# A change to a kernel

A Trainium2 kernel in Tile for eight cores. Each change is traced through the code before it is run; then its result is given, and at the end why.

## The inputs

From the reference program:

~~~python
D_MODEL = 1024
BATCH = 1
SEQ = 2048
DEPTH = 1
N_MIXERS = 2
EPS = 1e-6
ATT_Q_HEADS = 16
ATT_KV_HEADS = 4
ATT_GROUP = ATT_Q_HEADS // ATT_KV_HEADS
ATT_HEAD_DIM = 64
WINDOW = 128
ATT_BLOCK = 128
REL_BUCKETS = 32
REL_MAX_DIST = 128
RET_HEADS = 4
RET_QK_DIM = D_MODEL // RET_HEADS
RET_V_DIM = 2 * RET_QK_DIM
RET_CHUNK = 128
ROPE_BASE = 10000.0
FFN_HIDDEN = -(-8 * D_MODEL // (3 * 256)) * 256
kernel_name = 'hybrid_swa_sink_retention_encoder'
_drawn_inputs = setup_float32
def setup_float32(seed: int = 0) -> dict:
    key = jax.random.key(0)
    ks = jax.random.split(key, 20)
    D = D_MODEL
    n_att = (DEPTH + N_MIXERS - 1) // N_MIXERS
    n_ret = DEPTH // N_MIXERS
    f32 = jnp.float32
    def w(k, shape, fan_in, scale=1.0):
        return jax.random.normal(k, shape, f32) * (scale * fan_in ** -0.5)
    att_qkv_w = (ATT_Q_HEADS + 2 * ATT_KV_HEADS) * ATT_HEAD_DIM
    ret_in_w = 2 * RET_HEADS * RET_QK_DIM + 2 * RET_HEADS * RET_V_DIM
    gam = 1.0 - np.exp(np.linspace(math.log(1 / 32), math.log(1 / 512), RET_HEADS))
    base_logit = jnp.asarray(np.log(gam / (1.0 - gam)), f32)
    return {
        'x': jax.random.normal(ks[0], (BATCH, SEQ, D), f32),
        'c': jax.random.normal(ks[1], (BATCH, D), f32),
        'rel_bias': jax.random.normal(ks[2], (REL_BUCKETS, ATT_Q_HEADS), f32) * 0.5,
        'att_w_qkv': w(ks[3], (n_att, D, att_qkv_w), D),
        'att_w_o': w(ks[4], (n_att, ATT_Q_HEADS * ATT_HEAD_DIM, D), ATT_Q_HEADS * ATT_HEAD_DIM),
        'att_sink': jax.random.normal(ks[5], (n_att, ATT_Q_HEADS), f32),
        'ret_w_in': w(ks[6], (n_ret, D, ret_in_w), D),
        'ret_w_o': w(ks[7], (n_ret, RET_HEADS * RET_V_DIM, D), RET_HEADS * RET_V_DIM),
        'ret_decay_fwd': base_logit[None] + 0.1 * jax.random.normal(ks[8], (n_ret, RET_HEADS), f32),
        'ret_decay_bwd': base_logit[None] + 0.1 * jax.random.normal(ks[9], (n_ret, RET_HEADS), f32),
        'ada_w': w(ks[10], (DEPTH, D, 6 * D), D, 0.5),
        'ada_b': 0.02 * jax.random.normal(ks[11], (DEPTH, 6 * D), f32),
        'mix_norm_pre': 1.0 + 0.05 * jax.random.normal(ks[12], (DEPTH, D), f32),
        'mix_norm_post': 1.0 + 0.05 * jax.random.normal(ks[13], (DEPTH, D), f32),
        'ffn_norm_pre': 1.0 + 0.05 * jax.random.normal(ks[14], (DEPTH, D), f32),
        'ffn_norm_post': 1.0 + 0.05 * jax.random.normal(ks[15], (DEPTH, D), f32),
        'ffn_w_in': w(ks[16], (DEPTH, D, 2 * FFN_HIDDEN), D),
        'ffn_w_out': w(ks[17], (DEPTH, FFN_HIDDEN, D), FFN_HIDDEN),
    }
def setup_float32(seed=0):
    import zlib
    import numpy as np
    out = dict(_drawn_inputs(seed))
    spreads = {}
    factors = {'att_sink': 8.0,
     'mix_norm_pre': 4.959,
     'mix_norm_post': 3.444,
     'ffn_norm_pre': 3.089,
     'ffn_norm_post': 4.093}
    for name, (base, spread) in spreads.items():
        noise = np.random.default_rng([zlib.crc32(name.encode()), seed]).standard_normal(out[name].shape)
        drawn = base * np.exp(spread * noise) if base else spread * noise
        out[name] = __import__('jax').numpy.asarray(drawn.astype(out[name].dtype))
    for name, factor in factors.items():
        out[name] = (out[name] * factor).astype(out[name].dtype)
    return out
def setup_inputs():
    return {k: jnp.asarray(v).astype(jnp.bfloat16) for k, v in setup_float32(0).items()}
~~~

## The kernel

This version passes the check below.

~~~python
import math
from contextlib import ExitStack
import ml_dtypes
import numpy as np
import concourse.bass as bass
from concourse import mybir
from concourse.libnrt import (
    PhysicalAddress,
    get_dma_mask_from_physical,
    logical_to_physical_core_id,
)
from concourse.libnrt import TRN2_NUM_CORES_PER_NODE as NODE
F32 = mybir.dt.float32
BF16 = mybir.dt.bfloat16
F16 = mybir.dt.float16
ALU = mybir.AluOpType
ACTF = mybir.ActivationFunctionType
GROUPS = [list(range(8))]
NEG = -1e30
def input_shard_spec():
    return {}
def _chip(arm):
    me = arm.logical % 8
    return me, [logical_to_physical_core_id(arm.logical - me + r, arm.node_id_4, trn_type="TRN2") for r in range(8)]
def _engines(mask):
    return bin(mask).count("1")
def _bucket_table():
    t = np.zeros((33, 512), np.float32)
    for r in range(512):
        rel = r - 255
        n = abs(rel)
        nb, max_exact = 16, 8
        nf = np.float32(max(n, 1))
        large = max_exact + int(
            np.float32(np.log(nf / np.float32(max_exact))) / np.float32(math.log(128 / max_exact)) * np.float32(nb - max_exact)
        )
        large = min(large, nb - 1)
        t[(nb if rel > 0 else 0) + (n if n < max_exact else large), r] = 1.0
        if n > 128:
            t[32, r] = NEG
    return t
def kernel(tc, ins, outs):
    nc = tc.nc
    x = ins["x"][0]
    out = outs[0][0]
    wqkv = ins["att_w_qkv"][0]
    wo = ins["att_w_o"][0]
    adaw = ins["ada_w"][0]
    win = ins["ffn_w_in"][0]
    wout = ins["ffn_w_out"][0]
    onehot_d = nc.inline_tensor(_bucket_table().astype(ml_dtypes.bfloat16), name="bucket_onehot")
    edge = np.zeros((8, 2), np.float32)
    edge[0, 0] = 8 * NEG
    edge[7, 1] = 8 * NEG
    edge_d = nc.inline_tensor(edge, name="edge_mask")
    ident_d = nc.inline_tensor(np.eye(128, dtype=np.float32), name="ident128")
    pick = np.zeros((8, 4, 128), np.float32)
    for i, r in enumerate((0, 1, 6, 7)):
        pick[r, i, :] = 1.0
    sel_d = nc.inline_tensor(pick, name="gate_rows")
    ones_d = nc.inline_tensor(np.ones((4, 512), ml_dtypes.bfloat16), name="ones")
    pid = nc.partition_id()
    with ExitStack() as es:
        const = es.enter_context(tc.sbuf_pool(name="const", bufs=1))
        wpool = es.enter_context(tc.sbuf_pool(name="wts", bufs=13))
        act = es.enter_context(tc.sbuf_pool(name="act", bufs=1))
        work = es.enter_context(tc.sbuf_pool(name="work", bufs=2))
        dram = es.enter_context(tc.tile_pool(name="dram", bufs=1, space=bass.MemoryType.DRAM))
        psS = es.enter_context(tc.psum_pool(name="psS", bufs=3))
        psT = es.enter_context(tc.psum_pool(name="psT", bufs=2))
        psG = es.enter_context(tc.psum_pool(name="psG", bufs=3))
        E = mybir.EngineType
        order = es.enter_context(ExitStack())
        order.enter_context(tc.manual_schedule(engines={E.PE, E.DVE, E.Activation, E.Pool, E.SP}))
        def b2k(name, dt=BF16):
            return work.tile([128, 1024], dt, name=name, tag="b2k", bufs=5)
        def wtile(name):
            return wpool.tile([128, 4096], BF16, name=name, tag="w")
        aw1 = wtile("aw1")[:, 0:2048].rearrange("p (j n) -> p j n", j=8)
        nc.sync.dma_start(
            out=aw1, in_=adaw[:, bass.ds(pid * 256, 256)].rearrange("(p j) n -> p j n", j=8)
        )
        c_sb = const.tile([128, 8], BF16, name="c_sb")
        nc.scalar.dma_start(out=c_sb[:], in_=ins["c"][0].rearrange("(p j) -> p j", j=8))
        qT = act.tile([128, 4, 2, 2, 256], F16, name="qT")
        rb = const.tile([33, 16], BF16, name="rb")
        nc.vector.memset(rb[32:33, :], 1.0)
        zero = work.tile([128, 384], BF16, name="pts", bufs=3)
        nc.vector.memset(zero[:], 0.0)
        nc.scalar.dma_start(out=rb[0:32, :], in_=ins["rel_bias"][:, :])
        oh = const.tile([33, 512], BF16, name="oh")
        nc.scalar.dma_start(out=oh[:], in_=onehot_d[:, :])
        ident_f = const.tile([128, 128], F32, name="ident_f")
        nc.scalar.dma_start(out=ident_f[:], in_=ident_d[:, :])
        nc.vector.memset(qT[64:128, :, 0, :, :], 0.0)
        nc.vector.memset(qT[0:64, :, 1, :, :], 0.0)
        xs = act.tile([128, 2, 1024], BF16, name="xs")
        nc.sync.dma_start(
            out=xs[:], in_=x[bass.ds(pid * 256, 256), :].rearrange("(t p) d -> p t d", p=128)
        )
        wkv = wtile("wkv")
        wkv_v = wkv[:].rearrange("p (k n) -> p k n", k=8)
        nc.sync.dma_start(
            out=wkv_v[:, :, 0:256], in_=wqkv[:, 1024:1280].rearrange("(k p) n -> p k n", p=128)
        )
        nrow = const.tile([16, 128], BF16, name="nrow")
        nc.scalar.dma_start(out=nrow[0:8, :], in_=ins["mix_norm_pre"][0].rearrange("(k p) -> k p", p=128))
        nc.scalar.dma_start(out=nrow[8:16, :], in_=ins["ffn_norm_pre"][0].rearrange("(k p) -> k p", p=128))
        ab1 = const.tile([1, 256], BF16, name="ab1")
        nc.sync.dma_start(out=ab1[:], in_=ins["ada_b"][0:1, bass.ds(pid * 256, 256)])
        nrd = dram.tile([8, 512], BF16, name="nrd")
        nc.gpsimd.dma_start(out=nrd[0:2, :], in_=ins["mix_norm_post"][0].rearrange("(r n) -> r n", r=2))
        nc.gpsimd.dma_start(out=nrd[2:6, :], in_=ones_d[:, :])
        nc.gpsimd.dma_start(out=nrd[6:8, :], in_=ins["ffn_norm_post"][0].rearrange("(r n) -> r n", r=2))
        one = const.tile([1, 1], F16, name="one")
        nc.vector.memset(one[:], 1.0)
        def keep_warm(n):
            w = psS.tile([128, 384], F32, name="warm", tag="s")
            for _ in range(n):
                nc.tensor.matmul(w[:, 0:256], zero[:, 0:128], zero[:, 0:256], start=True, stop=True)
        mhalf = const.tile([128, 1], F32, name="mhalf")
        nc.vector.memset(mhalf[:], -0.5)
        rx_v = []
        def rstd_of(ssq, name):
            r = work.tile([128, 1], F32, name=name, tag="rstd", bufs=8)
            v = work.tile([128, 1], F32, name=name + "v", tag="rstd", bufs=8)
            nc.vector.tensor_scalar(v[:], ssq, 1024 * 1e-6, None, ALU.add)
            rx_v.append(nc.gpsimd.tensor_tensor(r[:], v[:], mhalf[:], ALU.pow))
            return r
        bvs = const.tile([128, 2, 4, 8], BF16, name="bvs")
        bvd = dram.tile([2, 512, 8], BF16, name="bvd")
        keep_warm(7)
        bvp = psG.tile([128, 4, 16], F32, name="bvp", tag="g")
        for j in range(4):
            nc.tensor.matmul(bvp[:, j, :], oh[:, j * 128 : (j + 1) * 128], rb[:], start=True, stop=True)
        nc.vector.tensor_scalar(bvs[:].rearrange("p t j h -> p j t h"), bvp[:].rearrange("p j (t h) -> p j t h", t=2), 8.0, None, ALU.mult)
        keep_warm(13)
        nc.scalar.dma_start(out=bvd[:].rearrange("t (j p) h -> p t j h", p=128), in_=bvs[:])
        m1s = work.tile([1, 256], F32, name="m1s", tag="f2k", bufs=2)
        m1 = const.tile([8, 256], F32, name="m1")
        with tc.collective(replica_groups=GROUPS, shared_outs=[m1[:]], sems=1) as cc:
            edge_sb = const.tile([128, 2], F32, name="edge_sb")
            nc.gpsimd.dma_start(
                out=edge_sb[:], in_=edge_d[bass.ds(pid, 1), :].rearrange("o n -> (o n)").partition_broadcast(128)
            )
            sink_b = const.tile([128, 16], BF16, name="sink_b")
            nc.gpsimd.dma_start(out=sink_b[:], in_=ins["att_sink"][0].partition_broadcast(128))
            th = const.tile([128, 8], F32, name="th")
            nc.scalar.activation(th[:], c_sb[:], ACTF.Tanh, scale=0.5)
            cu = const.tile([128, 8], F32, name="cu")
            nc.vector.scalar_tensor_tensor(cu[:], th[:], 1.0, c_sb[:], ALU.add, ALU.mult)
            cact = const.tile([128, 8], F16, name="cact")
            nc.vector.tensor_scalar(cact[:], cu[:], 0.5, None, ALU.mult)
            ident16 = const.tile([128, 128], F16, name="ident16")
            m1p = psG.tile([128, 512], F32, name="m1p", tag="g")
            for j in range(8):
                nc.tensor.matmul(m1p[0:1, 0:256], cact[:, j : j + 1], aw1[:, j, :], start=j == 0, stop=False)
            nc.tensor.matmul(m1p[0:1, 0:256], one[:], ab1[:], start=False, stop=True)
            keep_warm(9)
            nc.vector.tensor_copy(ident16[:], ident_f[:])
            ssq = [work.tile([128, 1], F32, name="ssq", bufs=8) for _ in range(2)]
            nc.scalar.activation(b2k("junk")[:], xs[:, 0, :], ACTF.Square, accum_out=ssq[0][:])
            nc.vector.tensor_tensor_reduce(
                b2k("junk")[:], xs[:, 1, :], xs[:, 1, :], 1.0, 0.0, ALU.mult, ALU.add, ssq[1][:]
            )
            m1s_copy = nc.vector.tensor_copy(m1s[:], m1p[0:1, 0:256])
            rx = [rstd_of(ssq[t][:], "rx") for t in range(2)]
            (recv,) = cc.sems
            inc = cc.remote_dma_broadcast_einops(m1[:], m1s[:], remote_sem=recv, repeat="R p f -> S (R p) f")
            cc.wait_inc(recv, inc, acquire=[m1[:]])
        sync_dep = mybir.DependencyInfo(mybir.DependencyClass.Sync, mybir.DependencyReason.DATA)
        bulk = []
        after = []
        def load(out_, in_, mb):
            d = nc.sync.dma_start(out=out_, in_=in_)
            if after:
                tc.add_manual_dep(d.ins, after.pop().ins.name, sync_dep)
            depth = 0.0
            for prev, size in reversed(bulk):
                depth += size
                if depth >= 1.0:
                    tc.add_manual_dep(d.ins, prev.ins.name, sync_dep)
                    break
            bulk.append((d, mb))
        wq = [wtile(f"wq{i}")[:].rearrange("p (k c) -> p k c", k=8) for i in range(2)]
        def load_columns(dst, n, c0):
            load(dst[:, :, n * 256 : (n + 1) * 256], wqkv[:, c0 : c0 + 256].rearrange("(k p) n -> p k n", p=128), 0.5)
        bias = act.tile([128, 5, 2, 128, 8], BF16, name="bias")
        def load_bias(i, j0, t):
            toep = bass.AP(bvd[:].tensor, bvd[:].offset + (t * 512 + j0) * 8, [[8, 128], [1, 1024]])
            load(bias[:, i, t], toep.rearrange("p (k h) -> p k h", h=8), 0.25)
        aw2 = wtile("aw2")[:].rearrange("p (j n) -> p j n", j=8)
        def load_aw2(i):
            load(
                aw2[:, :, i * 256 : (i + 1) * 256],
                adaw[:, bass.ds(pid * 512 + 2048 + i * 256, 256)].rearrange("(p j) n -> p j n", j=8),
                0.5,
            )
        load_columns(wq[0], 0, 0)
        after.append(rx_v[1])
        load_bias(3, 0, 0)
        load_columns(wkv_v, 1, 1280)
        load_bias(1, 256, 0)
        load_bias(2, 128, 0)
        hT = act.tile([128, 8, 256], F16, name="hT", tag="hg0")
        xns = []
        for t in range(2):
            xns.append(b2k("xn", F16))
            nc.vector.tensor_scalar(xns[t][:], xs[:, t, :], rx[t][:], 32.0, ALU.mult, ALU.mult)
        ident = const.tile([128, 128], BF16, name="ident")
        nc.vector.tensor_copy(ident[:], ident_f[:])
        for t in range(2):
            tp = psT.tile([128, 8, 128], F16, name="tp", tag="t")
            for k in range(8):
                nc.tensor.transpose(tp[:, k, :], xns[t][:, k * 128 : (k + 1) * 128], ident16[:])
            dst = hT[:, :, (1 - t) * 128 : (2 - t) * 128]
            if t == 0:
                nc.vector.tensor_copy(dst, tp[:])
            else:
                nc.scalar.copy(dst, tp[:])
        nps = psG.tile([128, 16], BF16, name="nps", tag="g")
        nc.tensor.transpose(nps[:], nrow[:], ident[0:16, 0:16])
        ncol = const.tile([128, 16], F32, name="ncol")
        nc.vector.tensor_copy(ncol[:], nps[:])
        m2s = work.tile([1, 512], F32, name="m2s", tag="f2k", bufs=2)
        def ada2_half(i):
            m2p = psG.tile([128, 512], F32, name="m2p", tag="g")
            for j in range(8):
                nc.tensor.matmul(
                    m2p[0:1, 0:256], cact[:, j : j + 1], aw2[:, j, i * 256 : (i + 1) * 256], start=j == 0, stop=False
                )
                if j == 3:
                    yield
            sl = slice(i * 256, (i + 1) * 256)
            nc.tensor.matmul(m2p[0:1, 0:256], one[:], ab2[:, sl], start=False, stop=True)
            nc.vector.tensor_tensor(m2s[:, sl], m2p[0:1, 0:256], nr[:, sl], ALU.mult)
            yield
        t1 = psG.tile([128, 2, 8], F32, name="t1", tag="g")
        for h in range(2):
            nc.tensor.transpose(t1[:, h, :], m1[:, h * 128 : (h + 1) * 128], ident_f[0:8, 0:8])
        keep_warm(6)
        sh1 = const.tile([128, 8], F32, name="sh1")
        a1 = const.tile([128, 8], F32, name="a1")
        nc.vector.tensor_copy(sh1[:].rearrange("p (r h) -> p r h", h=2), t1[:, :, 0:4].rearrange("p h r -> p r h"))
        nc.vector.scalar_tensor_tensor(
            a1[:].rearrange("p (r h) -> p r h", h=2),
            t1[:, :, 4:8].rearrange("p h r -> p r h"),
            1.0,
            ncol[:, 0:8].rearrange("p (r h) -> p r h", h=2),
            ALU.add,
            ALU.mult,
        )
        for k in range(8):
            if k in (2, 5):
                nc.scalar.activation(
                    hT[:, k, :], hT[:, k, :], ACTF.Identity, bias=sh1[:, k : k + 1], scale=a1[:, k : k + 1]
                )
            else:
                nc.vector.tensor_scalar(
                    hT[:, k, :], hT[:, k, :], a1[:, k : k + 1], sh1[:, k : k + 1], ALU.mult, ALU.add
                )
        flip = const.tile([128, 128], BF16, name="flip")
        nc.vector.tensor_copy(flip[:], ident_f[:, ::-1])
        nsink = const.tile([128, 16], F32, name="nsink")
        nc.vector.tensor_scalar(nsink[:], sink_b[:], -1.0, None, ALU.mult)
        kT = act.tile([128, 4, 4, 128], F16, name="kT")
        vv = act.tile([128, 4, 256], F16, name="vv")
        for pr in range(2):
            ps = psG.tile([128, 256], F32, name="psk", tag="g")
            for k in range(8):
                nc.tensor.matmul(
                    ps[:], wkv_v[:, k, pr * 128 : (pr + 1) * 128], hT[:, k, :], start=k == 0, stop=k == 7
                )
            for n in range(2):
                src = ps[n * 64 : n * 64 + 64, :].rearrange("p (t n) -> p t n", t=2)
                for half in (slice(0, 64), slice(64, 128)):
                    if pr == 0:
                        k_copy = nc.vector.tensor_copy(kT[half, 1:3, pr * 2 + n, :], src)
                    else:
                        k_copy = nc.scalar.copy(kT[half, 1:3, pr * 2 + n, :], src)
        after.append(k_copy)
        def q_proj(n):
            ps = psG.tile([128, 2, 256], F32, name="psq", tag="g")
            w = wq[n // 2]
            for u in range(2):
                c0 = (n % 2) * 256 + u * 128
                for k in range(8):
                    nc.tensor.matmul(ps[:, u, :], w[:, k, c0 : c0 + 128], hT[:, k, :], start=k == 0, stop=k == 7)
                    if k % 4 == 3 and (u, k) != (1, 7):
                        yield
            nc.vector.tensor_copy(qT[0:64, n, 0, :, :], ps[0:64, :, ::-1])
            nc.scalar.copy(qT[64:128, n, 1, :, :], ps[64:128, :, ::-1])
            yield
        for _ in q_proj(0):
            pass
        nc.vector.tensor_scalar(bias[:, 0, 0], bias[:, 3, 0], edge_sb[:, 0:1], None, ALU.add)
        for u in range(2):
            ps = psG.tile([128, 256], F32, name="psv", tag="g")
            for k in range(8):
                nc.tensor.matmul(
                    ps[:],
                    hT[:, k, u * 128 : (u + 1) * 128],
                    wkv_v[:, k, 256:512],
                    start=k == 0,
                    stop=k == 7,
                )
            nc.scalar.copy(vv[:, 1 + u, :], ps[:])
        load_columns(wq[0], 1, 256)
        load_columns(wq[1], 0, 512)
        for i, j0 in ((3, 0), (1, 256), (2, 128)):
            load_bias(i, j0, 1)
        load_columns(wq[1], 1, 768)
        for i in range(2):
            load_aw2(i)
        sel = const.tile([8, 4, 128], F32, name="sel")
        nc.sync.dma_start(out=sel[:], in_=sel_d[:, :, :])
        ab2 = const.tile([1, 512], BF16, name="ab2")
        nc.sync.dma_start(out=ab2[:], in_=ins["ada_b"][0:1, bass.ds(pid * 512 + 2048, 512)])
        nr = const.tile([1, 512], BF16, name="nr")
        nc.sync.dma_start(out=nr[:], in_=nrd[bass.ds(pid, 1), :])
        wot = []
        for i in range(2):
            t = wtile(f"wo{i}")
            for k in range(2):
                r0 = i * 512 + k * 256
                load(
                    t[:, k * 2048 : (k + 1) * 2048].rearrange("p (k n) -> p k n", k=2),
                    wo[r0 : r0 + 256, :].rearrange("(k p) n -> p k n", p=128),
                    0.5,
                )
            wot.append(t)
        with tc.collective(
            replica_groups=GROUPS,
            shared_outs=[t[:, d] for t in (kT, vv) for d in (0, 3)],
            sems=4,
            alternate_barrier_sems=True,
        ) as cc:
            for arm in tc.SwitchCoreId([mybir.EngineType.Pool], n=512):
                me, phys = _chip(arm)
                prev, here, nxt = phys[(me + 7) % 8], phys[me], phys[(me + 1) % 8]
                for t, i0 in ((kT, 0), (vv, 2)):
                    for src, dst, to, i in ((1, 0, nxt, 0), (2, 3, prev, 1)):
                        pa = PhysicalAddress.from_phys(to)
                        cc.remote_dma(
                            t[:, dst],
                            t[:, src],
                            remote_sem=cc.sems[i0 + i],
                            pid=pa.pnc,
                            routing_id=pa.rid,
                            dma_engine_mask=get_dma_mask_from_physical(here, to),
                        )
                    for dst, frm, i in ((0, prev, 0), (3, nxt, 1)):
                        cc.wait_inc(
                            cc.sems[i0 + i], _engines(get_dma_mask_from_physical(frm, here)), acquire=[t[:, dst]]
                        )
        for i, j, e in ((0, 3, 0), (4, 1, 1)):
            nc.gpsimd.tensor_scalar(bias[:, i, 1], bias[:, j, 1], edge_sb[:, e : e + 1], None, ALU.add)
        nc.gpsimd.tensor_scalar(bias[:, 4, 0], bias[:, 1, 0], edge_sb[:, 1:2], None, ALU.add)
        wit, wut = [None] * 11, []
        def load_ffn():
            for f in range(11):
                t = wtile(f"wi{f}")
                v = t[:].rearrange("p (k s n) -> p k s n", k=8, s=2)
                for s in range(2):
                    c0 = s * 2816 + f * 256
                    load(v[:, :, s, :], win[:, c0 : c0 + 256].rearrange("(k p) n -> p k n", p=128), 0.5)
                wit[f] = t
            for i in range(6):
                n = 4 if i < 5 else 2
                t = wtile(f"wu{i}")
                for k in range(n // 2):
                    r0 = i * 512 + k * 256
                    load(
                        t[:, k * 2048 : (k + 1) * 2048].rearrange("p (k n) -> p k n", k=2),
                        wout[r0 : r0 + 256, :].rearrange("(k p) n -> p k n", p=128),
                        0.5,
                    )
                wut.append(t)
        m2 = const.tile([8, 512], F32, name="m2")
        sh2 = const.tile([128, 8], F32, name="sh2")
        a2 = const.tile([128, 8], F32, name="a2")
        G = [act.tile([128, 1024], F32, name=f"G{i}") for i in range(2)]
        def ada2_send():
            for i in range(2):
                yield from ada2_half(i)
            with tc.collective(replica_groups=GROUPS, shared_outs=[m2[:]], sems=1) as cc:
                (recv,) = cc.sems
                inc = cc.remote_dma_broadcast_einops(m2[:], m2s[:], remote_sem=recv, repeat="R p f -> S (R p) f")
                cc.wait_inc(recv, inc, acquire=[m2[:]])
            yield
        def ada2_use():
            for i in range(4):
                ps = psG.tile([128, 512], F32, name="psg", tag="g")
                nc.tensor.matmul(ps[:], sel[:, i, :], m2[:], start=True, stop=True)
                nc.scalar.mul(G[i // 2][:, (i % 2) * 512 : (i % 2) * 512 + 512], ps[:], 32.0)
                yield
        def ada2_columns():
            t2 = psG.tile([128, 4, 8], F32, name="t2", tag="g")
            for q in range(4):
                nc.tensor.transpose(t2[:, q, :], m2[:, q * 128 : (q + 1) * 128], ident_f[0:8, 0:8])
            nc.vector.tensor_copy(
                sh2[:].rearrange("p (r q) -> p r q", q=4), t2[:, :, 2:4].rearrange("p q r -> p r q")
            )
            nc.vector.scalar_tensor_tensor(
                a2[:].rearrange("p (r q) -> p r q", q=4),
                t2[:, :, 4:6].rearrange("p q r -> p r q"),
                1.0,
                ncol[:, 8:16].rearrange("p (r q) -> p r q", q=4),
                ALU.add,
                ALU.mult,
            )
        aT = [act.tile([128, 8, 128], BF16, name=f"aT{b}", tag=f"ah{b}") for b in range(2)]
        def attention(b):
            nmax = work.tile([128, 16], F32, name="nmax")
            ssum = work.tile([128, 16], F32, name="ssum")
            an = b2k("an")[:].rearrange("p (h d) -> p h d", h=16)
            ps, ptss, pvs, ess = {}, {}, {}, {}
            def scores(i):
                h, n = i, i // 4
                s = psS.tile([128, 384], F32, name="s", tag="s")
                nc.tensor.matmul(
                    s[:].rearrange("p (j k) -> p j k", j=3),
                    qT[:, n, i % 2, i % 4 // 2, b * 128 : (b + 1) * 128],
                    kT[:, b : b + 3, n, :],
                    start=True,
                    stop=True,
                )
                nc.vector.tensor_tensor_reduce(
                    s[:].rearrange("p (j k) -> p j k", j=3),
                    s[:].rearrange("p (j k) -> p j k", j=3),
                    bias[:, 2 * b : 2 * b + 3, h // 8, :, h % 8],
                    -0.125,
                    nsink[:, h : h + 1],
                    ALU.add,
                    ALU.min,
                    nmax[:, h : h + 1],
                )
                p = work.tile([128, 384], BF16, name="p", bufs=5)
                nc.scalar.activation(
                    p[:], s[:], ACTF.Exp, bias=nmax[:, h : h + 1], scale=-1.0, accum_out=ssum[:, h : h + 1]
                )
                ps[i] = p
            def turn(i):
                p = ps.pop(i)
                pt = psT.tile([128, 3, 128], BF16, name="pt", tag="t")
                for j in range(3):
                    nc.tensor.transpose(pt[:, j, :], p[:, j * 128 : (j + 1) * 128], ident[:])
                pts = work.tile([128, 3, 128], BF16, name="pts", bufs=3)
                if i % 2 == 0:
                    nc.vector.tensor_copy(pts[:], pt[:])
                else:
                    nc.scalar.copy(pts[:], pt[:])
                ptss[i] = pts
            def sinks(pr):
                hs = slice(pr * 8, pr * 8 + 8)
                ess[pr] = work.tile([128, 8], F32, name="es")
                nc.vector.tensor_tensor(ess[pr][:], nmax[:, hs], nsink[:, hs], ALU.subtract)
                nc.scalar.activation(ess[pr][:], ess[pr][:], ACTF.Exp)
            def weigh(i):
                pr, d0 = i // 8, i // 4 * 64
                if i % 8 == 0:
                    pvs[pr] = psG.tile([128, 8, 64], F32, name="pv", tag="g")
                pts = ptss.pop(i)
                for j in range(3):
                    nc.tensor.matmul(
                        pvs[pr][:, i % 8, :],
                        pts[:, j, :],
                        vv[:, b + j, d0 : d0 + 64],
                        start=j == 0,
                        stop=j == 2,
                    )
                if i % 8 == 7:
                    hs = slice(pr * 8, pr * 8 + 8)
                    es_ = ess.pop(pr)
                    nc.vector.tensor_tensor(es_[:], es_[:], ssum[:, hs], ALU.add)
                    rin = work.tile([128, 8], F32, name="rin")
                    nc.vector.reciprocal(rin[:], es_[:])
                    nc.vector.tensor_tensor(
                        an[:, hs, :], pvs[pr][:], rin[:].unsqueeze(2).to_broadcast([128, 8, 64]), ALU.mult
                    )
            for i in range(16 + 6):
                if i < 16:
                    scores(i)
                if 0 <= i - 3 < 16:
                    turn(i - 3)
                if i in (9, 17):
                    sinks(i // 8 - 1)
                if 0 <= i - 5 < 16:
                    weigh(i - 5)
                if i == 21:
                    at = psT.tile([128, 8, 128], BF16, name="at", tag="t")
                    for k in range(8):
                        nc.tensor.transpose(
                            at[:, k, :], an[:, 2 * k : 2 * k + 2, :].rearrange("p a d -> p (a d)"), flip[:]
                        )
                    nc.vector.tensor_copy(aT[b][:, 0:4, :], at[:, 0:4, :])
                    nc.scalar.copy(aT[b][:, 4:8, :], at[:, 4:8, :])
                yield
        def ssq_half(sq, ps, i):
            junk = b2k("junk")
            nc.scalar.activation(junk[:, 0:512], ps[:], ACTF.Square, accum_out=sq[:, i : i + 1])
        def rstd_of_halves(sq, name):
            r = work.tile([128, 1], F32, name=name, tag="rstd", bufs=8)
            v = work.tile([128, 1], F32, name=name + "v", tag="rstd", bufs=8)
            nc.vector.scalar_tensor_tensor(v[:], sq[:, 0:1], 1024 * 1e-6, sq[:, 1:2], ALU.add, ALU.add)
            nc.gpsimd.tensor_tensor(r[:], v[:], mhalf[:], ALU.pow)
            return r
        x2 = [act.tile([128, 1024], F32, name=f"x2_{b}") for b in range(2)]
        h2T, gT = [None, None], [None, None]
        def attn_out(b):
            sq = work.tile([128, 2], F32, name="sq", bufs=4)
            tmp = []
            for i in range(2):
                ps = psG.tile([128, 512], F32, name="pso", tag="g")
                sl = slice(i * 512, (i + 1) * 512)
                for k in range(8):
                    wv = wot[k // 4][:].rearrange("p (k n) -> p k n", k=4)
                    nc.tensor.matmul(ps[:], aT[b][:, k, :], wv[:, k % 4, sl], start=k == 0, stop=k == 7)
                    if k in (1, 3, 5):
                        yield
                ssq_half(sq, ps, i)
                nc.vector.tensor_tensor(x2[b][:, sl], ps[:], G[0][:, sl], ALU.mult)
                yield
            r = rstd_of_halves(sq, "ro")
            yield
            sq = work.tile([128, 2], F32, name="sq", bufs=4)
            for i in range(2):
                sl = slice(i * 512, (i + 1) * 512)
                nc.vector.scalar_tensor_tensor(x2[b][:, sl], x2[b][:, sl], r[:], xs[:, b, sl], ALU.mult, ALU.add)
                junk = b2k("junk")
                nc.scalar.activation(junk[:, 0:512], x2[b][:, sl], ACTF.Square, accum_out=sq[:, i : i + 1])
            yield
            r = rstd_of_halves(sq, "r2")
            yield
            xn = b2k("xn", F16)
            for i in range(2):
                sl = slice(i * 512, (i + 1) * 512)
                nc.vector.tensor_scalar(xn[:, sl], x2[b][:, sl], r[:], 32.0, ALU.mult, ALU.mult)
            yield
            h2T[b] = act.tile([128, 8, 128], BF16, name=f"h2T{b}", tag=f"ah{b}")
            for half in range(2):
                tp = psT.tile([128, 4, 128], F16, name="tp", tag="t")
                for j in range(4):
                    k = half * 4 + j
                    nc.tensor.transpose(tp[:, j, :], xn[:, k * 128 : (k + 1) * 128], ident16[:])
                for j in range(4):
                    k = half * 4 + j
                    dst = h2T[b][:, k, :]
                    if half == 0:
                        nc.vector.tensor_scalar(
                            dst, tp[:, j, :], a2[:, k : k + 1], sh2[:, k : k + 1], ALU.mult, ALU.add
                        )
                    else:
                        nc.scalar.activation(
                            dst, tp[:, j, :], ACTF.Identity, bias=sh2[:, k : k + 1], scale=a2[:, k : k + 1]
                        )
            yield
        def ffn_in(b):
            gT[b] = act.tile([128, 22, 128], BF16, name=f"gT{b}", tag=f"hg{b}")
            for f in range(11):
                v = wit[f][:].rearrange("p (k s n) -> p k s n", k=8, s=2)
                ps = psG.tile([128, 4, 128], F32, name="psf", tag="g")
                for m in range(4):
                    for k in range(8):
                        nc.tensor.matmul(
                            ps[:, m, :],
                            v[:, k, m // 2, (m % 2) * 128 : (m % 2) * 128 + 128],
                            h2T[b][:, k, :],
                            start=k == 0,
                            stop=k == 7,
                        )
                    if m < 3:
                        yield
                t = work.tile([128, 2, 128], F32, name="tanh", bufs=2)
                nc.scalar.activation(t[:], ps[:, 0:2, :], ACTF.Tanh, scale=0.5)
                u = work.tile([128, 2, 128], F32, name="u", bufs=1)
                nc.vector.scalar_tensor_tensor(u[:], t[:], 1.0, ps[:, 0:2, :], ALU.add, ALU.mult)
                nc.vector.scalar_tensor_tensor(
                    gT[b][:, 2 * f : 2 * f + 2, :], u[:], 0.5, ps[:, 2:4, :], ALU.mult, ALU.mult
                )
                yield
        mine = [None, None]
        def ffn_out(b):
            sq = work.tile([128, 2], F32, name="sq", bufs=4)
            mine[b] = b2k(f"mine{b}")
            tmp = []
            for i in range(2):
                ps = psG.tile([128, 512], F32, name="psy", tag="g")
                sl = slice(i * 512, (i + 1) * 512)
                for k in range(22):
                    n = 4 if k < 20 else 2
                    wv = wut[k // 4][:, : n * 1024].rearrange("p (k n) -> p k n", k=n)
                    nc.tensor.matmul(ps[:], gT[b][:, k, :], wv[:, k % 4, sl], start=k == 0, stop=k == 21)
                ssq_half(sq, ps, i)
                t = work.tile([128, 512], F32, name="tmp", tag="f2k", bufs=2)
                nc.vector.tensor_tensor(t[:], ps[:], G[1][:, sl], ALU.mult)
                tmp.append(t)
            r = rstd_of_halves(sq, "ry")
            for i in range(2):
                sl = slice(i * 512, (i + 1) * 512)
                nc.vector.scalar_tensor_tensor(mine[b][:, sl], tmp[i][:], r[:], x2[b][:, sl], ALU.mult, ALU.add)
        def gather(b):
            ev = [wtile(f"ev{b}{i}") for i in range(2)]
            rows = out.rearrange("(r t p) d -> t r p d", r=8, t=2)[b]
            def slot(r, n=1):
                return ev[r // 4][:, (r % 4) * 1024 : (r % 4 + n) * 1024]
            with tc.collective(
                replica_groups=GROUPS, shared_outs=[e[:] for e in ev], sems=4, alternate_barrier_sems=True
            ) as cc:
                ffn_out(b)
                for arm in tc.SwitchCoreId([mybir.EngineType.Pool, mybir.EngineType.SP], n=512):
                    me, phys = _chip(arm)
                    root = PhysicalAddress.from_phys(phys[0])
                    masks = [get_dma_mask_from_physical(p, phys[0]) for p in phys]
                    if me:
                        cc.remote_dma(
                            slot(me),
                            mine[b][:],
                            remote_sem=cc.sems[me // 2],
                            pid=root.pnc,
                            routing_id=root.rid,
                            dma_engine_mask=masks[me],
                        )
                    else:
                        nc.sync.dma_start(out=rows[0], in_=mine[b][:])
                        cc.wait_entry_barrier(synchronizes=[e[:] for e in ev])
                        for p in range(4):
                            r0, n = (1, 1) if p == 0 else (2 * p, 2)
                            cc.wait_inc(cc.sems[p], sum(map(_engines, masks[r0 : r0 + n])), acquire=[slot(r0, n)])
                            nc.sync.dma_start(
                                out=rows[r0 : r0 + n].rearrange("r p d -> p r d"),
                                in_=slot(r0, n).rearrange("p (r d) -> p r d", r=n),
                            )
        def run(gen, n):
            return [next(gen, done) for _ in range(n)][-1] is done
        def finish(gen):
            for _ in gen:
                pass
        done = object()
        at0, at1 = attention(0), attention(1)
        o0, o1 = attn_out(0), attn_out(1)
        f0, f1 = ffn_in(0), ffn_in(1)
        q1, q2, q3, m2g = q_proj(1), q_proj(2), q_proj(3), ada2_send()
        g2g = ada2_use()
        run(q1, 1)
        run(at0, 3)
        finish(q1)
        load_ffn()
        for g in (q2, q3, m2g):
            for i in range(4):
                run(at0, 1)
                run(g, 1)
        run(at0, 1)
        for i in range(5):
            run(at0, 1)
            if i % 2 == 0:
                run(at1, 1)
        finish(m2g)
        run(g2g, 2)
        finish(at0)
        for i in range(8):
            run(o0, 1)
            if i % 2:
                run(at1, 1)
        run(g2g, 2)
        ada2_columns()
        while not run(o0, 1):
            run(at1, 1)
        for f in range(44):
            run(f0, 1)
            if f % 2:
                run(at1, 1)
            if f > 20 and (f < 28 or f % 2):
                run(o1, 1)
        finish(f0)
        finish(o1)
        finish(f1)
        gather(0)
        gather(1)
~~~

## The check

Each version is built for the chip and then run in the instruction-level simulator with its race detector on. The run must end, and the outputs must be finite and agree with the reference within bounds. A version can fail by a data race, a semaphore race, a deadlock, NaN or inf, wrong values, a read of memory that it has not written, or a refusal by the build. The simulator fills memory that was never written with NaN and refuses most reads of bytes that still belong to an earlier tile. Tile gives a tile its slot at its first write; tiles of one tag take their slots in the order in which the code first writes them, while other ready work may be reordered; a deadlock over slots is found when the kernel is built. The race detector takes semaphore waits and drains, with what follows from them, as order. Queue order serves between TensorE's matmuls and transposes, except in the row-tile case below; on another engine it does not order a compute instruction's write after an earlier compute instruction's read, whatever the distance. It also counts as data races, when nothing orders them, two engines on one PSUM bank and 32-partition quadrant, reads included; two matmuls from different row tiles of one tiling mode into one bank and quadrant; and two Pool instructions in which different Q7 cores both read or both write the same 16 partitions, the cores being counted from each operand's start partition. A wait on an engine's compute instruction covers its earlier compute instructions. Most reads of SBUF or PSUM bytes last written under another tensor's name are refused, padding included.

## Change 1, to the kernel above

~~~diff
--- before.py
+++ after.py
@@ -94,6 +94,8 @@
         nc.scalar.dma_start(out=ident_f[:], in_=ident_d[:, :])
         nc.vector.memset(qT[64:128, :, 0, :, :], 0.0)
         nc.vector.memset(qT[0:64, :, 1, :, :], 0.0)
+        ab1 = const.tile([1, 256], BF16, name="ab1")
+        nc.sync.dma_start(out=ab1[:], in_=ins["ada_b"][0:1, bass.ds(pid * 256, 256)])
         xs = act.tile([128, 2, 1024], BF16, name="xs")
         nc.sync.dma_start(
             out=xs[:], in_=x[bass.ds(pid * 256, 256), :].rearrange("(t p) d -> p t d", p=128)
@@ -106,8 +108,6 @@
         nrow = const.tile([16, 128], BF16, name="nrow")
         nc.scalar.dma_start(out=nrow[0:8, :], in_=ins["mix_norm_pre"][0].rearrange("(k p) -> k p", p=128))
         nc.scalar.dma_start(out=nrow[8:16, :], in_=ins["ffn_norm_pre"][0].rearrange("(k p) -> k p", p=128))
-        ab1 = const.tile([1, 256], BF16, name="ab1")
-        nc.sync.dma_start(out=ab1[:], in_=ins["ada_b"][0:1, bass.ds(pid * 256, 256)])
         nrd = dram.tile([8, 512], BF16, name="nrd")
         nc.gpsimd.dma_start(out=nrd[0:2, :], in_=ins["mix_norm_post"][0].rearrange("(r n) -> r n", r=2))
         nc.gpsimd.dma_start(out=nrd[2:6, :], in_=ones_d[:, :])
@@ -309,9 +309,9 @@
         load_columns(wq[1], 0, 512)
         for i, j0 in ((3, 0), (1, 256), (2, 128)):
             load_bias(i, j0, 1)
-        load_columns(wq[1], 1, 768)
         for i in range(2):
             load_aw2(i)
+        load_columns(wq[1], 1, 768)
         sel = const.tile([8, 4, 128], F32, name="sel")
         nc.sync.dma_start(out=sel[:], in_=sel_d[:, :, :])
         ab2 = const.tile([1, 512], BF16, name="ab2")
@@ -642,35 +642,35 @@
         f0, f1 = ffn_in(0), ffn_in(1)
         q1, q2, q3, m2g = q_proj(1), q_proj(2), q_proj(3), ada2_send()
         g2g = ada2_use()
-        run(q1, 1)
         run(at0, 3)
         finish(q1)
         load_ffn()
-        for g in (q2, q3, m2g):
-            for i in range(4):
+        for g, k, n in ((q2, 1, 4), (m2g, 1, 3), (q3, 2, 2)):
+            for i in range(n):
                 run(at0, 1)
-                run(g, 1)
+                run(g, k)
+        finish(m2g)
+        run(at0, 3)
+        run(at1, 1)
         run(at0, 1)
-        for i in range(5):
-            run(at0, 1)
-            if i % 2 == 0:
-                run(at1, 1)
-        finish(m2g)
+        run(at1, 1)
+        run(at0, 4)
         run(g2g, 2)
+        ada2_columns()
         finish(at0)
         for i in range(8):
             run(o0, 1)
             if i % 2:
                 run(at1, 1)
-        run(g2g, 2)
-        ada2_columns()
-        while not run(o0, 1):
+        for i in range(3):
+            run(o0, 1)
             run(at1, 1)
+        finish(o0)
         for f in range(44):
             run(f0, 1)
-            if f % 2:
-                run(at1, 1)
-            if f > 20 and (f < 28 or f % 2):
+            if f == 2 or f == 4:
+                run(g2g, 1)
+            if run(at1, 1) and (f < 24 or f % 2):
                 run(o1, 1)
         finish(f0)
         finish(o1)
~~~

### Trace

1. Hunks in the diff's order.
 - `ab1` (const, [1,256] BF16) and its SP load move ahead of the `xs` load.
 - The old `ab1` lines go.
 - `load_columns(wq[1], 1, 768)` moves behind the two `load_aw2` calls: SP order, the `bulk` chain, tag `w`.
 - Driver: the early `run(q1, 1)` goes. q2, m2g and q3 are interleaved in a new order, `ada2_columns()` moves earlier, and `g2g` steps 3 and 4 move into the ffn loop. at1 and o1 are paced differently. Touched: tags `g`, `t`, `s`, `p`, `pts`, `es`, `b2k`, the m2 collective, and the order of writes to `qT`, `G`, `a2`, `sh2`.

2. `ab1`. Its one reader is `nc.tensor.matmul(m1p[0:1, 0:256], one[:], ab1[:], ...)`, much later. The tile has its own name in a bufs=1 pool, and `pid` is defined at the top. Shape and source slice are unchanged. Closed.

3. SP loads. After the move the sequence is wq0 half 1 (0.5), wq1 half 0 (0.5), three biases (0.25 each), aw2 twice (0.5 each), wq1 half 1 (0.5), then the small loads and wo. `load` only adds dependencies on an entry already in `bulk` and on what it pops from `after`, so every edge points backwards. `after` holds `k_copy`, popped by the first of these, as before. wq1 is still first written before aw2, so the order in tag `w` does not change.

4. Does the tag `w` queue stall forever? Before load_ffn the tiles are aw1, wkv, wq0, wq1, aw2, wo0, wo1: 7 of 13. wi0 to wi5 fill it. wi6 to wi10 need five releases: aw1 and wkv are finished; wq0 is finished with q1, by `finish(q1)` before `load_ffn()`; wq1 needs q3; aw2 needs m2g. PE work up to those points reads wq1, aw2, `ab2` and `nr`, all issued on SP ahead of load_ffn. wu0 and wu1 can take wo0 and wo1 after o1, and the rest wait on f1's reads of wi tiles. PE up to there needs no wu tile. No cycle.

5. q_proj yields at (0,3), (0,7), (1,3) and after the copies: 4 steps, with the `qT` copies in the fourth. Trips by hand:
 - `run(at0, 3)`: i=0..2, n=0, projected earlier. `finish(q1)` writes n=1.
 - (q2,1,4): at0 i=3,4,5,6, with n=1 from i=4. q2's fourth step writes n=2 after i=6.
 - (m2g,1,3): i=7,8,9. i=8 reads n=2, already written.
 - (q3,2,2): i=10 and two steps, i=11 and two steps, so n=3 is written.
 - `run(at0, 3)`: i=12 reads n=3, already written.
 
 Is any `qT` read emitted before its write? No; the closest is i=12, directly after q3 and the finish of m2g.

6. Tag `g`, three slots; a tile is open from its first write until its last emitted access. Step i=5 opens pv0 while q2's psq is open: 2. q2 closes after i=6. m2g step 1 opens m2p (2), step 2 closes it after the `m2s` multiply, and step 3 opens the second m2p (2). q3 opens psq while pv0 and m2p are open: 3. It closes after i=11. `finish(m2g)` closes m2p, i=12 (weigh 7) closes pv0, and i=13 opens pv1. No fourth tile is first written while three are open, so this stretch holds no cycle.

7. m2g has 2+2 yields plus one after the collective. Three steps run in the loop; `finish(m2g)` runs the second half's end and the send. `m2s` is fully written by both halves before the broadcast. The order of collectives stays m1, kv, m2, gather 0, gather 1, and Pool's own order is unchanged: the bias adds come first, the attn_out pows after. Each core's send waits only for its own matmuls and the kv collective ahead on Pool, which needs kT and vv. PE work before the send also needs the kv halo, already emitted. No cross-core loop.

8. Tag `p`, bufs=5: written in step i, last read in step i+3. After at0 i=14, p12, p13 and p14 are open. at1 i=0 makes 4. at0 i=15 makes 5, then turn(12) brings it to 4. at1 i=1 makes 5: p13, p14, p15, p0', p1'. at0 i=16 writes no score and turn(13) frees one. `run(at0, 4)` covers i=16..19, freeing p14 and p15 by i=18. A sixth would be needed only if another at1 step came before i=16; none does. The limit is reached exactly, not passed.

9. Tag `pts`, bufs=3: turn at i+3, weigh at i+5, so at most 3 in one attention. at1 first turns at its i=3, inside the o0 loop, after `finish(at0)`. `zero`, in the same tag, was last read by the warm matmuls. `es`: at0's second is closed at i=20, before at1 i=9. `nmax` and `ssum` take two slots for two attentions. `an` for at0 closes at i=21; at1's opens at its i=12. `b2k` then holds at most an, xn and junk, below five.

10. `run(g2g, 2)` writes G[0] halves and `ada2_columns()` writes `sh2` and `a2`, all after the m2 collective is emitted. pv1 is the only other open `g` tile. `psg` and `t2` are each closed at once. `ncol` and `sel` come earlier. o0 reads G[0] in its fourth step and `a2` in its thirteenth: both written.

11. o0 yields 13 times: eight in the first loop, three in the second, the rest by `finish(o0)`. at1 has 2 steps, plus 4, plus 3: nine, i=0..8. h2T[0] is therefore written before f0. It shares `ah0` with aT[0], whose last reads are in o0's matmuls, earlier. gT[0] takes hT's `hg0` slot; hT's last reads are q3's.

12. The ffn loop: f=0 runs at1 i=9, f=12 runs i=21, which writes aT[1]. At f=13 `run(at1, 1)` returns True and o1 takes its first step. Could o1 read aT[1] early? The `and` stops it until the generator is exhausted. o1 gets f=13..23, 11 steps, then odd f: 25 and 27 make thirteen. Further calls on an exhausted generator return `done`.

13. `g` in that loop: at f=2, psf (three matmul groups in), pv0' and psg make 3; psg closes with `nc.scalar.mul`. At f=3 psf closes, and at1 i=12 closes pv0'. At f=4 psf opens, psg opens and closes, then at1 i=13 opens pv1'. From f=13 pv1' is closed (weigh 15 at i=20, f=11), leaving psf and pso. Never four.

14. G[1]: its halves are written at f=2 and f=4; the first reader is `ffn_out` in gather(0). All four g2g steps run. Tags `t` and `s` open and close inside one step, so interleaving cannot strand them.

15. PSUM pairs: those of the new neighbours m2p, psq, psf and psg that are open at once sit in separate tiles, hence separate banks. psq's two readers take partitions 0-63 and 64-127, different quadrants, and the PSUM page of the Trainium skill says those do not collide. Accumulation groups that interleave (m2p with psq) lie in different banks, and that page confines the clearing by a group's first matmul to its own bank.

16. Weighing: no fault was found. The riskiest change is the two at1 steps laced into at0's tail against `p`'s five slots; the `run(at0, 4)` after the second at1 step, beginning with turn(13), closes it. Next is the third open `g` tile when q3 starts, q3's psq, closed after i=11, before i=13 opens pv1. The forecast is a pass.

Verdict before the run: it passes the check (chance of passing: 94 in 100).

### Result

The version passed the check.

## Why change 1 passed

A near version read memory that it had not written, or went out of bounds:

~~~text
concourse.bass_interp.WorkerFailure: Worker process crashed during simulation: 1 (exit code 1), 2 (exit code 1), 3 (exit code 1), 4 (exit code 1), 5 (exit code 1), 6 (exit code 1), 7 (exit code 1), 8 (exit code 1)
Worker 1 raised RuntimeError: Attempt to read data for sbuf tensor qT_130 (id: 8) accessed memory that's partially uninitialized
(The other workers' errors are in this exception's `raised`, and on stderr.)
~~~

From that version to this one:

~~~diff
--- before.py
+++ after.py
@@ -646,9 +646,9 @@
         finish(q1)
         load_ffn()
-        for g, k in ((q2, 1), (m2g, 1), (q3, 2)):
-            for i in range(4 // k):
+        for g, k, n in ((q2, 1, 4), (m2g, 1, 3), (q3, 2, 2)):
+            for i in range(n):
                 run(at0, 1)
                 run(g, k)
-        run(m2g, 1)
+        finish(m2g)
         run(at0, 3)
         run(at1, 1)
~~~

The near version broke in the order in which `scores` reads `qT` and `q_proj` writes it. `scores(i)` reads `qT[:, n, ...]` with `n = i // 4`, so `scores(12)` is the first reader of n=3. `q_proj(3)` writes its non-zero halves only in its fourth step, after the last matmuls.

The lines that hold this are `((q2, 1, 4), (m2g, 1, 3), (q3, 2, 2))` and `run(at0, 3)` after `finish(m2g)`. After `run(at0, 3)` has emitted i=0..2, q2 goes with i=3..6, m2g with i=7..9 and q3 with i=10 and 11. The `qT` copies for n=3 are therefore emitted before i=12.

In the near version `range(4 // k)` gave m2g four trips, i=7..10, so q3 got i=11 and i=12. Each trip runs `at0` first, so `scores(12)` came before q3's third and fourth steps. Only the memset halves of n=3 were written by then, which fits "sbuf tensor qT_130" being "partially uninitialized". The message does not give the index, but n=3 is the only one read ahead of its copies: n=0 and n=1 are complete before i=3, and n=2 is complete after i=6, before i=8 reads it.

The rule comes from the code and the message: a read emitted ahead of its only writer finds unwritten bytes.

On a chip. No chip run of this version is shown, and a pass in the simulator leaves that open.

The trace in hindsight. The forecast was right. Step 5 decided it: it walked the trips and put i=12 "directly after q3 and the finish of m2g", the order that the near version lacked. Step 6 recounts correctly to at most three open tiles in tag `g`, and step 8 to exactly five in tag `p`. Two clauses are inexact, and neither changes a conclusion. Step 4 lists `nr` among what PE work reads, but the `nc.vector.tensor_tensor` into `m2s` reads it. Step 7 says that the send waits "only" for its own matmuls and the kv collective, which leaves out that multiply, the bias adds that the same step puts first on Pool, and the peers' ready signals. The result settles that the build found no slot cycle in tags `w`, `g`, `p` or `pts`. Step 16 named the `p` slots and the third `g` tile as the risks and left out the `qT` order, which step 5 had closed.

To carry over. When generators that emit instructions are re-paced, count by hand the step that emits each write and the step that emits its first read, including which generator runs first within a trip.
